# A change to a kernel

A Trainium2 kernel in raw Bass. Each change is traced through the code before it is run; then its result is given, and at the end why.

## The inputs

From the reference program:

~~~python
D_MODEL = 1024
BATCH = 1
SEQ = 1024
DEPTH = 2
DEC_BATCH = 1
DEC_SEQ = 32
PAST_LEN = 128
CHUNK = 64
N_META = 16
HEAD_DIM = 64
N_HEADS = 8
N_KV_HEADS = 2
N_GROUPS = N_HEADS // N_KV_HEADS
IDX_HEADS = 4
IDX_DIM = 64
ROT_DIM = HEAD_DIM // 4
ROPE_THETA = 500000.0
CONV_DIM = D_MODEL // 2
CONV_WIDTH = 3
D_FF = 4 * D_MODEL
TOPK_MAX = 256
Q_BLOCK = 128
EPS = 1e-6
Q_COLS = N_HEADS * HEAD_DIM
KV_COLS = N_KV_HEADS * HEAD_DIM
END_Q = Q_COLS
END_K = END_Q + KV_COLS
END_V = END_K + KV_COLS
END_IQ = END_V + IDX_HEADS * IDX_DIM
END_IK = END_IQ + IDX_DIM
END_IW = END_IK + IDX_HEADS
END_CB = END_IW + CONV_DIM
END_CC = END_CB + CONV_DIM
END_CX = END_CC + CONV_DIM
END_GA = END_CX + D_MODEL
D_IN = END_GA + D_MODEL
kernel_name = "hybrid_dsa_shortconv_stream_step"
_drawn_inputs = setup_inputs
def setup_inputs(seed: int = 0) -> dict:
    key = jax.random.key(seed)
    ks = jax.random.split(key, 16)
    f32 = jnp.float32
    def nrm(k, shape, scale):
        return jax.random.normal(k, shape, f32) * scale
    return {
        "x_prompt": nrm(ks[0], (BATCH, SEQ, D_MODEL), 1.0),
        "x_sample": nrm(ks[1], (DEC_BATCH, DEC_SEQ, D_MODEL), 1.0),
        "cache_k": nrm(ks[2], (DEPTH, DEC_BATCH, PAST_LEN, N_KV_HEADS, HEAD_DIM), 1.0),
        "cache_v": nrm(ks[3], (DEPTH, DEC_BATCH, PAST_LEN, N_KV_HEADS, HEAD_DIM), 1.0),
        "cache_kidx": nrm(ks[4], (DEPTH, DEC_BATCH, PAST_LEN, IDX_DIM), 1.0),
        "state_conv": nrm(ks[5], (DEPTH, DEC_BATCH, CONV_WIDTH - 1, CONV_DIM), 1.0),
        "meta_tokens": nrm(ks[6], (N_META, D_MODEL), 1.0),
        "norm_gains": 1.0 + nrm(ks[7], (DEPTH, 4, D_MODEL), 0.05),
        "w_in": nrm(ks[8], (DEPTH, D_MODEL, D_IN), D_MODEL ** -0.5),
        "conv_w": nrm(ks[9], (DEPTH, CONV_WIDTH, CONV_DIM), CONV_WIDTH ** -0.5),
        "w_attn_out": nrm(ks[10], (DEPTH, Q_COLS, D_MODEL), Q_COLS ** -0.5),
        "w_conv_out": nrm(ks[11], (DEPTH, CONV_DIM, D_MODEL), CONV_DIM ** -0.5),
        "w_o": nrm(ks[12], (DEPTH, D_MODEL, D_MODEL), D_MODEL ** -0.5),
        "w_up": nrm(ks[13], (DEPTH, D_MODEL, D_FF), D_MODEL ** -0.5),
        "w_down": nrm(ks[14], (DEPTH, D_FF, D_MODEL), D_FF ** -0.5),
    }
def setup_inputs(seed=0):
    import zlib
    import numpy as np
    out = dict(_drawn_inputs(seed))
    spreads = {}
    factors = {}
    for name, (base, spread) in spreads.items():
        noise = np.random.default_rng([zlib.crc32(name.encode()), seed]).standard_normal(out[name].shape)
        drawn = base * np.exp(spread * noise) if base else spread * noise
        out[name] = __import__('jax').numpy.asarray(drawn.astype(out[name].dtype))
    for name, factor in factors.items():
        out[name] = (out[name] * factor).astype(out[name].dtype)
    return out
~~~

## The kernel

This version passes the check below. Parts that the changes do not touch are left out, as marked.

~~~python
import numpy as np
import concourse.bass as bass
from concourse import mybir
from contextlib import ExitStack
F32, F32R, U32, BF16 = mybir.dt.float32, mybir.dt.float32r, mybir.dt.uint32, mybir.dt.bfloat16
I32 = mybir.dt.int32
ALU, ACT, AX = mybir.AluOpType, mybir.ActivationFunctionType, mybir.AxisListType
P = 128
D_MODEL, SEQ, DEPTH, DEC_SEQ, PAST = 1024, 1024, 2, 32, 128
CHUNK, N_META, HD, NH, NKV, NIDX, ROT = 64, 16, 64, 8, 2, 4, 16
CONV, D_FF, TOPK_P, TOPK_S, EPS = 512, 4096, 256, 40, 1e-6
GROUP = NH // NKV
# ... lines 13 to 19 left out
QWL = [n // 8 * 2 for n in TL]
# ... lines 21 to 25 left out
SPECIAL = SEQ // P
MS = N_META + DEC_SEQ
ORDER = [SPECIAL] + list(range(SPECIAL))
ROWS = [P] * SPECIAL + [MS]
# ... lines 30 to 75 left out
EXT = [N_META + P * (i + 1) for i in range(SPECIAL)] + [MS + PAST]
# ... lines 77 to 95 left out
def key_tiles(t):
    if t == SPECIAL:
        return [(0, SEQ, MS, SPECIAL), (MS, PAST0, PAST, SPECIAL + 1)]
    return [(N_META + P * j, P * j, P, j) for j in range(t + 1)] + [(0, META0, N_META, SPECIAL)]
# ... lines 100 to 106 left out
MT_AT = (DEC_SEQ, 0, 64)
NST = MT_AT[2] + N_META
NGRP = 9 * NKV
# ... lines 110 to 138 left out
def build(nc, d):
    ctx = ExitStack()
    with ctx:
        names = set()
        def sem(name):
            assert name not in names
            names.add(name)
            return ctx.enter_context(nc.semaphore(name))
# ... lines 147 to 157 left out
        def at(name, shape, dt, offset):
            return nc.alloc_sbuf_tensor_at(name, shape, dt, offset=offset)
# ... lines 160 to 165 left out
        r_q = region(10 * 256 * 4 + 2 * NCOL * 4)
        r_w = region(4 * 1024 * 4)
        X = at("X", [P, KT, T], F32, r_x)
# ... lines 169 to 178 left out
        def area(p, ra, rh):
# ... lines 180 to 186 left out
            return (put("WQ", [P, KT, 2, QC], F32R, ra),
# ... lines 188 to 202 left out
                    put("PA", [P, 2 * GROUP, LONG], F32, rk + 12288),
                    put("O2", [P, 2, 2, P], F32, rk + 12288 + 2 * GROUP * LONG * 4),
# ... lines 205 to 214 left out
        assert len(AREA[0][UNIT_SK]) == 8
        PB = at("PB", [P, GROUP, LONG], F32, r_x)
        assert GROUP * LONG <= SC_COLS
        def prob(PA, i, g):
            return PA[:, i % 3 * GROUP + g, :] if i % 3 < 2 else PB[:, g, :]
        V = at("V", [P, 10, NKV * HD], F32, r_q)
        IK = at("IK", [P, 2, NCOL], F32R, r_q + 10 * 256 * 4)
        SQ = at("SQ", [P, 2, T], F32, r_q)
        SS = at("SS", [P, T], F32, r_q + 2 * ROW)
        RS = at("RS", [P, T], F32, r_q + 3 * ROW)
        W = at("W", [P, 2, 2, KT, P], F32R, r_w)
        WF = ([at("WF%d" % i, [P, 2, HALF, P], F32R, r_w + 4096 * i) for i in range(4)]
              + [at("WF%d" % (4 + i), [P, 2, HALF, P], F32R, r_x + (o * T * 4 + 31) // 32 * 32) for i, o in enumerate((0, 1, 3))])
        WS = {f: at("WS%d" % f, [P, 2, HALF, P], F32, r_w + 4096 * f) for f in (2, 3)}
        S4F = at("S4F", [P, HALF, P], F32, r_x + (2 * T * 4 + 31) // 32 * 32)
        TB = [at("TB%d" % i, [P, HWM], F32, r_x + ((4 + i) * T * 4 + 31) // 32 * 32) for i in range(4)]
        DW = [at("DW%d" % i, [P, 2, UNITK, P], F32R, o)
              for i, o in enumerate((r_w, r_w + 2 * UCOLS * 4, r_q + 3 * ROW, r_q))]
        M1 = at("M1", [P, HWM], F32, r_q + 2 * ROW)
        U2 = at("U2", [P, HWM], F32, r_q + 2 * ROW + HWM * 4)
        U3 = at("U3", [P, HWM], F32, r_q + 4 * ROW)
        assert 2 * HWM * 4 <= ROW and 4 * ROW + HWM * 4 <= 10 * 256 * 4 + 2 * NCOL * 4
# ... lines 237 to 240 left out
        assert 3 * QC * 4 <= NBLK * P * 4 + 4384
        R0 = at("R0", [P, EXT[7]], F32, r_e)
        KH = at("KH", [P, 4, P], F32R, r_w + NBLK * P * 4 + 4384)
        assert NBLK * P * 4 + 4384 + 2048 <= 16384 and QC * 4 <= 4384 and EXT[7] <= QC
        r_m = r_x + SC_COLS * 4
        R1 = at("R1", [P, EXT[7]], F32, r_m)
        QH = at("QH", [P, NH, P], F32R, r_m + 4160)
        PR = at("PR", [P, 3, PAST], F32, r_q + 4 * NKV * HD * 4)
        assert 4160 + 4096 <= MB_COLS * 2 and 3 * PAST <= 4 * NKV * HD
# ... lines 250 to 263 stand in the diff
        RAW = own("RAW", [P, 2, QC], F32)
        DR = [RAW[:, 0, 0:UCOLS], RAW[:, 1, 0:UCOLS], at("DR2", [P, UCOLS], F32, r_q + 2 * ROW)[:, :],
              at("DR3", [P, UCOLS], F32, r_w + 4 * UCOLS * 4)[:, :]]
        assert 2 * UCOLS * 4 <= 2 * ROW and UCOLS * 4 <= ROW and 5 * UCOLS * 4 <= 16384
        assert 3 * ROW + 2 * UCOLS * 4 <= 10 * 256 * 4 + 2 * NCOL * 4
# ... lines 269 to 273 left out
        CST = own("CST", [P, sum(CONST_COLS.values())], F32)
# ... lines 275 to 287 left out
        LEAST = own("LEAST", [P, 3 * GROUP], F32)
        TAIL = own("TAIL", [P, GROUP], F32)
        DEN = own("DEN", [P, 3 * GROUP], F32)
        RDEN = own("RDEN", [P, 3 * GROUP], F32)
# ... lines 292 to 294 left out
        PS = ctx.enter_context(nc.psum_tensor("PS", [P, 8, 512], F32))
        def bank(b, n=3, l=0):
            return PS[:, b:b + n, 0:CWL[l]]
        def ch(ap):
            return ap.rearrange("p (c n) -> p c n", c=NCH)
        flat = PS[:, :, :].rearrange("p b n -> p (b n)")
# ... lines 301 to 325 left out
        mt_clear, vm_made, mt_hi, mt_made = sem("mt_clear"), sem("vm_made"), sem("mt_hi"), sem("mt_made")
# ... lines 327 to 330 left out
        cc_drained, conv_drained, conv_step = sem("cc_drained"), sem("conv_drained"), sem("conv_step")
        conv_hi, conv_lo, conv_out = sem("conv_hi"), sem("conv_lo"), sem("conv_out")
        conv_tap = sem("conv_tap")
        qs_in, ks_in = [sem("qs_in0"), sem("qs_in1"), sem("qs_in2")], [sem("ks_in%d" % i) for i in range(len(KEY_PARTS))]
        logit_done, masked, tail_masked = sem("logit_done"), sem("masked"), sem("tail_masked")
# ... lines 336 to 341 stand in the diff
        item_done, item_drained = sem("item_done"), sem("item_drained")
        sqc_made, sqc_added, sqd_made, sqd_added = (
            sem("sqc_made"), sem("sqc_added"), sem("sqd_made"), sem("sqd_added"))
        sumc_done, meanc_made, stdc_done, rsc_step, dnc_made, rsc_bcast, rsc_copied = (
            sem("sumc_done"), sem("meanc_made"), sem("stdc_done"), sem("rsc_step"), sem("dnc_made"),
# ... lines 347 to 364 left out
        N_TOP = {SPECIAL: TOPK_S // 8 * 2, 1: (EXT[1] - TOPK_P) // 8 * 2 + 3}
        N_TOPK = 8 + sum(N_TOP.values()) + 8 * 7 + 1 + len(SEARCHED) * (BITS + 1) + 4 + 2 * BITS
# ... lines 367 to 371 left out
        def slot(l, i):
            return PS[:, 2 * (i % 4):2 * (i % 4) + 2, 0:QWL[l]]
# ... lines 374 to 385 left out
            return l * len(SUMMED) + SUMMED.index(n) + 1
        STEPS = [(a, kv, kt) for a in range(9) for kv in range(NKV) for kt in range(len(key_tiles(ORDER[a])))]
        NU = len(STEPS)
        def rows_at(u):
# ... lines 390 to 395 stand in the diff
        block = ctx.enter_context(nc.Block())
        @block.sync
        def _(sp):
            sp.dma_start(X[:, 4:KT, side(0)], d["xT"][:, 4:KT, side(0)]).then_inc(x_in[0], 16)
            sp.dma_start(CST[:, :], d["consts"]).then_inc(inputs_in, 16)
            sp.wait_ge(x_in[0], 32)
            for l in range(DEPTH):
                for k in range(KT):
# ... lines 404 to 406 left out
                    if l == 0 and 2 <= k < 5:
                        sp.dma_start(RX[:, k - 2, :], d["w_qkv"][k]).then_inc(rx_in[k - 2], 16)
                        continue
                    if l == 0 and k == 5:
                        sp.dma_start(V[:, 9, :], d["past_v"][0]).then_inc(past_in, 16)
# ... lines 412 to 423 left out
                for n in range(NUNIT):
# ... lines 425 to 427 left out
                    elif n < 2:
                        sp.wait_ge(raw_split, l * NRAW + KT + S_DOWN + 2)
                    elif n == 2:
# ... lines 431 to 460 left out
        def _(g_):
# ... lines 462 to 464 left out
            def split(hi, lo, raw, count):
                one = ones[:, 0:1].broadcast_to(list(raw.shape))
                g_.tensor_tensor(hi, raw, one, ALU.mult).then_inc(hi_split, 1)
                g_.wait_ge(hi_split, count)
                g_.tensor_tensor(lo, raw, hi.bitcast(F32), ALU.subtract).then_inc(raw_split, 1)
            def wq_lo(l, k):
                WQ = AREA[l][0]
                g_.wait_ge(wq_hi, l * KT + k + 1)
                g_.tensor_tensor(WQ[:, k, 1, :], raw_q(l, k), WQ[:, k, 0, :].bitcast(F32), ALU.subtract)\
                  .then_inc(raw_split, 1)
            def edge_add(l, i, j):
# ... lines 476 to 481 left out
                else:
                    g_.wait_ge(sqe_added, n)
                    g_.tensor_tensor(S0[:, :], SQE[:, j % 2, :], S0[:, :], ALU.add).then_inc(sqe_added, 1)
            for k in range(KT):
                wq_lo(0, k)
            for l in range(DEPTH):
                (WQ, A, ALO, CU, CY, CB, CC, GS, WR, SQC, SQD, DNC, H, HN, KS, QS, PA, O2, WD, FB, FL, SK, TT, TF, WE) = AREA[l]
# ... lines 489 to 494 left out
                for s in range(2):
# ... lines 496 to 498 left out
                        g_.wait_ge(ks_stored, (l + 1) * 9 * 16)
                        g_.wait_ge(cache_out, (l + 1) * 9 * 16)
                    g_.wait_ge(raw_in[s], (l * (NRAW // 2) + KT // 2 + 2) * 16)
                    split(W[:, s, 0, :, :].rearrange("p k n -> p (k n)"),
# ... lines 503 to 509 stand in the diff
                            g_.wait_ge(raw_in[s], (l * (NRAW // 2) + KT // 2 + g + 1) * 16)
                            g_.wait_ge(slab_done, l * NDONE + g * 2 + s - 1 - other)
                            split(W[:, s, 0, :, :].rearrange("p k n -> p (k n)"),
                                  W[:, s, 1, :, :].rearrange("p k n -> p (k n)"),
                                  RAW[:, s, 0:KT * P], l * NSPLIT + g * 2 + s + 1 - before)
                split_slabs(2, S_WO // 2)
                for j in range(KT + 2):
                    i = S_WO + j
                    g_.wait_ge(raw_in[i % 2], (l * (NRAW // 2) + KT // 2 + i // 2 + 1) * 16)
                    if j == 0:
                        g_.wait_ge(slab_done, l * NDONE + S_WO - 1)
                        hi, lo = W[:, 0, 0, :, :], W[:, 0, 1, :, :]
                    elif j < KT:
                        g_.wait_ge(slab_done, l * NDONE + S_WO)
                        hi, lo = WR[:, j - 1, 0, :, :], WR[:, j - 1, 1, :, :]
                    else:
                        g_.wait_ge(item_done, l * len(ITEMS) + NCH)
                        g_.wait_ge(slab_done, l * NDONE + S_WO)
                        hi, lo = W[:, j - KT, 0, :, :], W[:, j - KT, 1, :, :]
                    split(hi.rearrange("p k n -> p (k n)"), lo.rearrange("p k n -> p (k n)"),
                          RAW[:, i % 2, 0:KT * P], l * NSPLIT + i + 1)
                for c in range(NCH):
                    for j in range(KT):
# ... lines 533 to 539 left out
                        else:
                            g_.wait_ge(sqd_added, i)
                            g_.tensor_tensor(ss, SQD[:, j % 2, 0:CWL[l]], ss, ALU.add).then_inc(sqd_added, 1)
# ... lines 543 to 545 left out
                def forms(g, first=False):
                    n = l * NSTR + g
                    i = (l * (NRAW // 2) + KT // 2 + (S_UP + NPLAIN) // 2 + g + 1) * 16
                    def lo(f, value, done):
                        g_.wait_ge(form_hi, n * NPROD + f + 1)
                        g_.tensor_tensor(WF[f][:, 1, :, :], value, WF[f][:, 0, :, :].bitcast(F32), ALU.subtract)\
# ... lines 552 to 554 left out
                    g_.tensor_tensor(S1F[:, :, :], a21, a22, ALU.add).then_inc(sum_made, 1)
                    lo(0, a11, form_made)
# ... lines 557 to 561 left out
                    g_.tensor_tensor(WS[2][:, 1, :, :], S1F[:, :, :], a11, ALU.subtract).then_inc(sum_made, 1)
# ... lines 563 to 566 left out
                    g_.tensor_tensor(S4F[:, :, :], a12, WS[2][:, 1, :, :], ALU.subtract).then_inc(sum_made, 1)
# ... lines 568 to 570 left out
                    g_.tensor_tensor(WS[3][:, 1, :, :], a21, a11, ALU.subtract).then_inc(sum_made, 1)
# ... lines 572 to 581 left out
                for n in range(NUNIT):
                    hi, lo = (DW[n % 4][:, w, :, :].rearrange("p k n -> p (k n)") for w in range(2))
                    g_.wait_ge(unit_hi, l * NUNIT + n + 1)
                    g_.tensor_tensor(lo, unit_value(l, n), hi.bitcast(F32), ALU.subtract).then_inc(unit_lo, 1)
                for j in range(KT):
                    i = S_DOWN + j
                    g_.wait_ge(raw_in[i % 2], (l * (NRAW // 2) + KT // 2 + i // 2 + 1) * 16)
                    if j == 0:
                        g_.wait_ge(unit_done, (l + 1) * NUNIT - 2)
                        hi, lo = W[:, 0, 0, :, :], W[:, 0, 1, :, :]
                    else:
                        g_.wait_ge(unit_done, (l + 1) * NUNIT)
                        hi, lo = WD[:, j - 1, 0, :, :], WD[:, j - 1, 1, :, :]
# ... lines 595 to 604 left out
                else:
                    g_.wait_ge(xt_edge[2], DEPTH * 16)
                    for j in TAIL_ROWS:
                        x = X[:, j, side(2, l)]
                        g_.wait_ge(edge_scaled, (l * NCH + 2) * KT + j + 1)
                        g_.tensor_tensor(x, x, XR[:, j, 0:CWL[l]], ALU.add).then_inc(x_tail, 1)
        @block.tensor
        def _(pe):
# ... lines 613 to 679 left out
            for l in range(DEPTH):
# ... lines 681 to 830 left out
                def logits(i, g):
                    a, kv = divmod(i, NKV)
                    t = ORDER[a]
                    m, k = ROWS[t], ROW_NO[i, g]
                    if kv == 0 and (i, g - 1) not in ROW_NO:
                        if a != 2 and a < 4:
                            part = (a + 1) // 2
                            pe.wait_ge(ks_in[part], (l + 1) * (32 if part == 1 else 16))
                        pe.wait_ge(qs_in[a % 3], (l * 3 + a // 3 + 1) * 16)
                    if k >= 2:
                        before, q = ROW_UNITS[k - 2]
                        if q < 0:
                            pe.wait_ge(tail_masked, (l * NKV + before % NKV + 1) * GROUP)
                        else:
                            pe.wait_ge(masked, (l * NGRP + before) * GROUP + q + 1)
                    c0 = 1024 * (k % 2) + SHIFT[t]
                    if g < 0:
                        units = [(q, N_META * q, 0, N_META) for q in range(GROUP)]
                    else:
                        units = [(g, dst, key, w) for dst, key, w in row_pieces(t)]
                    for q, dst, key, w in units:
                        for x in range(2):
                            last = nc.tensor.matmul(flat[0:m, c0 + dst:c0 + dst + w],
                                                    QS[:, a % 3, GROUP * kv + q, 0:m],
                                                    KS[:, 2 * kv + x, key:key + w],
                                                    start=(x == 0), stop=(x == 1))
                    last.then_inc(logit_done, 1)
                def turn_p(u):
                    a, kv, kt = STEPS[u]
                    t, i = ORDER[a], NKV * a + kv
                    m = ROWS[t]
                    dst, _, w, _ = key_tiles(t)[kt]
                    if u >= 2:
                        pe.wait_ge(pt_made, l * NU + u - 1)
                    if w == N_META:
                        pe.wait_ge(mt_made, (l * (NGRP - NKV) + i - NKV + 1) * 2)
                    for g in range(GROUP):
                        if kt == 0:
                            pe.wait_ge(p_ready, (l * NGRP + i) * GROUP + g + 1)
                        if w == N_META:
                            last = nc.tensor.transpose(PS[0:NST, 4 + u % 2, g * m:(g + 1) * m],
                                                       MT[0:m, i % 2, g, :].bitcast(F32), cst["ident"][0:m, 0:m])
                        else:
                            last = nc.tensor.transpose(PS[0:w, 4 + u % 2, g * m:(g + 1) * m],
                                                       prob(PA, i, g)[0:m, dst:dst + w], cst["ident"][0:m, 0:m])
                    last.then_inc(turned_p, 1)
                def values(u):
                    a, kv, kt = STEPS[u]
                    t = ORDER[a]
                    m = ROWS[t]
                    _, _, w, vt = key_tiles(t)[kt]
                    pe.wait_ge(pt_made, l * NU + u + 1)
# ... lines 883 to 904 stand in the diff
                        pe.wait_ge(masked, (l + 1) * NGRP * GROUP)
                        slab_in(l, S_MERGE + g * 2 + s)
                        pe.wait_ge(merge_drained, l * NMERGE + g * 2 + s + 1)
                        slab(l, g, s, 3, A, range(4, 8), signal=False, cw=CWL[l])
                        pe.wait_ge(o_hi, (l + 1) * 18)
                        pe.wait_ge(o_lo, (l + 1) * 18)
# ... lines 911 to 922 left out
                for n, (j, c) in enumerate(ITEMS):
                    if j == 0:
                        continue
# ... lines 926 to 1102 left out
        def _(act):
            def copy(out, in_):
                return nc.scalar.activation(out, in_, ACT.Copy)
# ... lines 1106 to 1127 left out
            def h_rows(l, i, js):
                H, HN = AREA[l][12:14]
                for j in js:
                    act.wait_ge(hn_made, (l * NCH + i) * KT + j + 1)
                    copy(H[:, 0, j, side(i)], HN[:, j, side(i)]).then_inc(hq_hi, 1)
            def wq_high(l, ks):
                for k in ks:
# ... lines 1135 to 1141 left out
                    copy(AREA[l][0][:, k, 0, :], raw_q(l, k)).then_inc(wq_hi, 1)
            def past(l):
# ... lines 1144 to 1147 left out
                act.dma_start(V[:, 9, :], d["past_v"][l:l + 1].rearrange("a p x n -> p (a x n)")).then_inc(past_in, 16)
                act.dma_start(PR[:, :, :], d["past_k"][l:l + 1].rearrange("a p x n -> p (a x) n")).then_inc(past_in, 16)
            def past_split(l):
                act.wait_ge(past_in, (l + 1) * 32)
                copy(IK[:, 0, KEY0 + PAST0:NCOL], PR[:, 0, :]).then_inc(past_hi, 1)
                copy(KH[:, 0:4:2, :], PR[:, 1:3, :]).then_inc(past_hi, 1)
            act.dma_start(X[:, 0:4, side(0)], d["xT"][:, 0:4, side(0)]).then_inc(x_in[0], 16)
            act.wait_ge(inputs_in, 16)
            copy(identr[:], cst["ident"][:]).then_inc(consts_ready, 1)
# ... lines 1157 to 1175 left out
            for l in range(DEPTH):
# ... lines 1177 to 1188 left out
                def copy_out(n):
# ... lines 1190 to 1197 left out
                    for b in range(3):
                        act.wait_ge(proj_done, nn * 3 + b + 1)
                        copy(SB[0:m, b * QG:(b + 1) * QG], PS[0:m, b, 0:QG]).then_inc(sb_copied, 1)
# ... lines 1201 to 1207 left out
                def stage(n):
# ... lines 1209 to 1216 left out
                    copy(ST[0:m, 0:12, 0:HD],
                         SB[0:m, 0:C_IK].rearrange("p (h c) -> p h c", c=HD)).then_inc(st_hi, 1)
                    for half in range(2):
                        copy(ST[0:m, 12:18:2, half * HD:(half + 1) * HD],
                             SB[0:m, C_IK:C_V].rearrange("p (h c) -> p h c", c=HD)).then_inc(st_hi, 1)
# ... lines 1222 to 1232 left out
                def cc_copy(j):
# ... lines 1234 to 1236 left out
                    copy(ch(CC[:, :]), bank(conv_bank(3 * j))).then_inc(cc_drained, 1)
# ... lines 1238 to 1253 left out
                for n, t in enumerate(ORDER):
# ... lines 1255 to 1279 left out
                    copy(KH[:, :, 0:m], PS[:, 3, :].rearrange("p (h n) -> p h n", h=4)[:, :, 0:m])\
# ... lines 1281 to 1290 left out
                def conv_hi_copy(j):
                    act.wait_ge(conv_drained, l * 8 + 2 * j + 2)
                    copy(A[:, 0, 4 + j, :], CB[:, :]).then_inc(conv_hi, 1)
# ... lines 1294 to 1300 left out
                def gate(g, s, rows):
# ... lines 1302 to 1306 left out
                    act.dma_start(rows, GS[:, s, 0:TL[l]]).then_inc(gates_stored[s], 16)
                def q_load(a):
                    m = ROWS[ORDER[a]]
                    act.dma_start(QS[:, a % 3, :, 0:m].bitcast(F32), d["qs_keep"][ORDER[a], :, :, 0:m])\
# ... lines 1311 to 1325 left out
                k_load(0)
                act.wait_ge(half_h, l * 2 + 2)
                q_load(0)
                k_load(1)
                gate(NGATE // 2 - 1, 1, d["gates"][NGATE - 1, :, 0:TL[l]])
# ... lines 1331 to 1336 stand in the diff
                    act.wait_ge(o_made, (l * 18 + i + 1) * 2)
                    copy(A[:, 0, 2 * kv:2 * kv + 2, t * P:t * P + m], O2[:, i % 2, :, 0:m]).then_inc(o_hi, 1)
                def exponent(i, g):
                    t, c = ORDER[i // NKV], i % 3 * GROUP + g
                    m, row = ROWS[t], prob(PA, i, g)[0:ROWS[t], 0:EXT[t]]
                    act.wait_ge(masked, (l * NGRP + i) * GROUP + g + 1)
                    nc.scalar.activation(row, row, ACT.Exp, bias=LEAST[0:m, c:c + 1], scale=-1.0,
                                         accum_out=DEN[0:m, c:c + 1]).then_inc(exp_done, 1)
                for g in range(GROUP):
                    exponent(0, g)
                behind = [(1, g) for g in range(GROUP)]
                i = 0
                for u, (a, kv, kt) in enumerate(STEPS):
                    t = ORDER[a]
                    m, w = ROWS[t], key_tiles(t)[kt][2]
# ... lines 1352 to 1369 stand in the diff
                def gate_load(i, s):
                    for buf, i0 in ((GA, 0), (GB, 8)):
                        act.dma_start(buf[:, s, 0:TL[l]], d["gates"][bass.ds(i0 + i, 1), :, 0:TL[l]]
                                      .rearrange("a p c -> p (a c)")).then_inc(gate_in[s], 16)
                def merge_tile(g, s, more):
                    n = l * NMERGE + g * 2 + s
                    act.wait_ge(merge_step, n + 1)
                    copy(H[:, 0, bass.ds(g * 2 + s, 1), 0:TL[l]].rearrange("p a n -> p (a n)"), MM[:, s, 0:TL[l]])\
# ... lines 1378 to 1382 left out
                act.wait_ge(pv_done, (l + 1) * NU)
# ... lines 1384 to 1389 left out
                for s in range(2):
                    n = l * NMERGE + NMERGE - 2 + s
                    act.wait_ge(merge_step, n + 1)
                    copy(H[:, 0, NMERGE - 2 + s, 0:TL[l]], MM[:, s, 0:TL[l]]).then_inc(m_hi, 1)
                def wo_item(n):
# ... lines 1395 to 1398 left out
                    nc.scalar.activation(SQC[:, n % 3, 0:CWL[l]], PS[:, n % 6, 0:CWL[l]], ACT.Square).then_inc(sqc_made, 1)
                    copy(X[:, j, c * CWL[l]:(c + 1) * CWL[l]], PS[:, n % 6, 0:CWL[l]]).then_inc(item_drained, 1)
# ... lines 1401 to 1404 left out
                def std_c(e):
                    mean_root(mid_no(l, e), PS[0:PIECE, 6, e * 3:e * 3 + 3])
                def rs_c(e):
                    c = EVENTS[e][1]
                    act.wait_ge(rsc_bcast, mid_no(l, e) + 1)
                    copy(RS[:, c * CWL[l]:(c + 1) * CWL[l]], PS[:, 7, 0:CWL[l]]).then_inc(rsc_copied, 1)
# ... lines 1411 to 1458 left out
                def t_high(i):
                    hw = 2 * QWL[l]
                    for k in range(HALF):
# ... lines 1462 to 1465 left out
                        copy(TT[:, i, 0, k, 0:hw], TF[:, i, 1, k, 0:hw]).then_inc(t_hi, 1)
# ... lines 1467 to 1485 left out
                def form_high(g, f, first=False):
# ... lines 1487 to 1498 left out
                    copy(WF[f][:, 0, :, :], value[f]).then_inc(form_hi, 1)
# ... lines 1500 to 1529 left out
                def form_first_high(kk):
                    k, cols = first_slot(l, kk)
                    if kk < NFORM - 1:
                        act.wait_ge(f_in[kk // HALF], (l * 7 + 1) * 16)
                        copy(H[:, 0, k, cols], HN[:, k, cols]).then_inc(f_hi, 1)
                    else:
                        act.wait_ge(up_sq, (l + 1) * NSQ - 3)
                        copy(H[:, 0, k, cols], SQ[:, 0, quad(l, 0)]).then_inc(f_hi, 1)
# ... lines 1538 to 1550 left out
                def form_highs(q, kks):
                    for kk in kks:
                        act.wait_ge(f_in[kk // HALF], (l * 7 + q + 1) * 16)
                        copy(FB[q % 2][:, 0, kk, 0:2 * QWL[l]], FL[q % 2][:, kk, 0:2 * QWL[l]]).then_inc(f_hi, 1)
                def unit_high(n):
# ... lines 1556 to 1570 left out
                    copy(DW[n % 4][:, 0, :, :].rearrange("p k n -> p (k n)"), unit_value(l, n)).then_inc(unit_hi, 1)
# ... lines 1572 to 1578 left out
                def a_high(j):
                    act.wait_ge(a_in[j // HALF], (l + 1) * 16)
                    copy(A[:, 0, j, 0:4 * QWL[l]], ALO[:, j, 0:4 * QWL[l]]).then_inc(a_hi, 1)
# ... lines 1582 to 1602 left out
                with act.Fori(0, GFORM) as g:
                    def rows(r_):
# ... lines 1605 to 1672 left out
                def down_square(m):
# ... lines 1674 to 1678 left out
                    nc.scalar.activation(PS[:, 4 + m % 2, 0:CWL[l]], X[:, j, side(i, l)], ACT.Square).then_inc(dsq_made, 1)
# ... lines 1680 to 1732 left out
        def _(dve):
            V_ = nc.vector
            def newton(q, dn):
# ... lines 1736 to 1742 left out
                V_.scalar_tensor_tensor(s, s, 0.5, r, ALU.mult, ALU.add).then_inc(rsc_step, 1)
# ... lines 1744 to 1752 left out
            def edge_add(l, i, j):
# ... lines 1754 to 1759 left out
                else:
                    dve.wait_ge(sqe_added, n)
                    V_.tensor_tensor(S0[:, :], S0[:, :], SQE[:, j % 2, :], ALU.add).then_inc(sqe_added, 1)
# ... lines 1763 to 1781 left out
            def hn_rows(l, i, js):
                H, HN = AREA[l][12:14]
                dve.wait_ge(rsc_bcast, edge_no(l, 0, i) + 1)
                def lo(j):
                    dve.wait_ge(hq_hi, (l * NCH + i) * KT + j + 1)
                    V_.tensor_tensor(H[:, 1, j, side(i)], HN[:, j, side(i)], H[:, 0, j, side(i)].bitcast(F32),
                                     ALU.subtract).then_inc(hq_lo, 1)
                for j in js:
                    V_.scalar_tensor_tensor(HN[:, j, side(i)], X[:, j, side(i)], cst["gain"][:, l * 32 + j:l * 32 + j + 1],
                                            PS[:, 7 if i == 2 else 6, 0:CW], ALU.mult, ALU.mult).then_inc(hn_made, 1)
# ... lines 1792 to 1796 left out
            def past_low(l):
                dve.wait_ge(past_hi, (l + 1) * 2)
                V_.tensor_tensor(IK[:, 1, KEY0 + PAST0:NCOL], PR[:, 0, :], IK[:, 0, KEY0 + PAST0:NCOL].bitcast(F32),
                                 ALU.subtract).then_inc(past_lo, 1)
                V_.tensor_tensor(KH[:, 1:4:2, :], PR[:, 1:3, :], KH[:, 0:4:2, :].bitcast(F32),
                                 ALU.subtract).then_inc(past_lo, 1)
            def add_item(l, n):
# ... lines 1804 to 1808 left out
                else:
                    if n != NCH:
                        dve.wait_ge(sqc_added, l * len(ITEMS) + n)
                    V_.tensor_tensor(ss, ss, SQC[:, n % 3, 0:CWL[l]], ALU.add).then_inc(sqc_added, 1)
            def inv_rms_c(l, e):
                newton(mid_no(l, e), DNC[0:PIECE, e % 2, :, :])
            def mid_rows(l, c, js):
# ... lines 1816 to 1819 left out
                def lo(j):
                    dve.wait_ge(h2_hi, i + j + 1)
                    V_.scalar_tensor_tensor(H[:, 1, j, cols], X[:, j, cols],
                                            cst["gain"][:, l * 32 + 16 + j:l * 32 + 17 + j],
                                            H[:, 0, j, cols].bitcast(F32), ALU.mult, ALU.subtract).then_inc(h2_lo, 1)
                for j in js:
# ... lines 1826 to 1831 left out
                    V_.tensor_tensor(X[:, j, cols], X[:, j, cols], HN[:, j, cols], ALU.add).then_inc(x_mid, 1)
# ... lines 1833 to 1846 left out
            for l in range(DEPTH):
                (WQ, A, ALO, CU, CY, CB, CC, GS, WR, SQC, SQD, DNC, H, HN, KS, QS, PA, O2, WD, FB, FL, SK, TT, TF, WE) = AREA[l]
                def rotate(n):
# ... lines 1850 to 1866 left out
                    V_.tensor_tensor(heads[:, :, 0:ROT], RT[0:m, 0, :, :], RT[0:m, 1, :, :],
                                     ALU.add).then_inc(roped, 1)
                def lo_parts(n):
# ... lines 1870 to 1874 left out
                    V_.tensor_tensor(ST[0:m, 0:12, HD:P], SB[0:m, 0:C_IK].rearrange("p (h c) -> p h c", c=HD),
                                     ST[0:m, 0:12, 0:HD].bitcast(F32), ALU.subtract).then_inc(st_lo, 1)
                    for half in range(2):
                        V_.tensor_tensor(ST[0:m, 13:18:2, half * HD:(half + 1) * HD],
                                         SB[0:m, C_IK:C_V].rearrange("p (h c) -> p h c", c=HD),
                                         ST[0:m, 12:18:2, 0:HD].bitcast(F32), ALU.subtract).then_inc(st_lo, 1)
                def add_scores(n, h):
# ... lines 1882 to 1893 left out
                    else:
                        dve.wait_ge(idx_added, l * 32 + 4 * j + h)
                        V_.scalar_tensor_tensor(row, src, w, row, ALU.mult, ALU.add).then_inc(idx_added, 1)
# ... lines 1897 to 1950 left out
                def conv_lo_part(j):
                    dve.wait_ge(conv_hi, l * 4 + j + 1)
                    V_.tensor_tensor(A[:, 1, 4 + j, :], CB[:, :], A[:, 0, 4 + j, :].bitcast(F32),
                                     ALU.subtract).then_inc(conv_lo, 1)
# ... lines 1955 to 1968 left out
                def kth_large(t, n):
                    m, e, copy = ROWS[t], EXT[t], RANK
# ... lines 1971 to 2048 left out
                kth_large(SPECIAL, TOPK_S)
# ... lines 2050 to 2055 left out
                for c, t in enumerate(RANKED):
                    make_mask(c, t)
                dve.wait_ge(mask0, (l + 1) * 2)
                assert k_[0] == N_TOPK, (k_[0], N_TOPK)
                def mask_row(i, g):
                    a = i // NKV
                    t, k = ORDER[a], ROW_NO[i, g]
                    m, c0, c = ROWS[t], 1024 * (k % 2) + SHIFT[t], i % 3 * GROUP + g
                    dve.wait_ge(logit_done, l * NROW + k + 1)
                    if i >= 3:
                        dve.wait_ge(turned_p, l * NU + ENDS[i - 3])
                    if g < 0:
                        for q in range(GROUP):
                            last = V_.tensor_tensor_reduce(
                                prob(PA, i, q)[0:m, 0:N_META], flat[0:m, c0 + N_META * q:c0 + N_META * (q + 1)],
                                MB[0:m, MB_OFF[t]:MB_OFF[t] + N_META], -HD ** -0.5, 3e38, ALU.add, ALU.min,
# ... lines 2072 to 2075 left out
                    lo, start = EXT[t] - w, 3e38
                    if lo:
                        dve.wait_ge(tail_masked, (l * NKV + i % NKV) * GROUP + g + 1)
                        start = TAIL[0:m, g:g + 1]
                    V_.tensor_tensor_reduce(prob(PA, i, g)[0:m, lo:lo + w], flat[0:m, c0:c0 + w],
                                            MB[0:m, MB_OFF[t] + lo:MB_OFF[t] + lo + w], -HD ** -0.5, start,
                                            ALU.add, ALU.min, LEAST[0:m, c:c + 1]).then_inc(masked, 1)
                def normalise(i, g):
                    t, c, n = ORDER[i // NKV], i % 3 * GROUP + g, (l * NGRP + i) * GROUP + g + 1
                    m, row_ = ROWS[t], prob(PA, i, g)[0:ROWS[t], 0:EXT[t]]
# ... lines 2086 to 2088 left out
                    V_.tensor_scalar(row_, row_, RDEN[0:m, c:c + 1], None, ALU.mult).then_inc(p_ready, 1)
                def outputs(i):
                    a, kv = divmod(i, NKV)
                    m = ROWS[ORDER[a]]
                    dve.wait_ge(pv_done, l * NU + ENDS[i])
# ... lines 2094 to 2099 stand in the diff
                def o_lo_part(i):
                    a, kv = divmod(i, NKV)
                    t, m = ORDER[a], ROWS[ORDER[a]]
                    dve.wait_ge(o_hi, l * 18 + i + 1)
                    V_.tensor_tensor(A[:, 1, 2 * kv:2 * kv + 2, t * P:t * P + m], O2[:, i % 2, :, 0:m],
                                     A[:, 0, 2 * kv:2 * kv + 2, t * P:t * P + m].bitcast(F32),
                                     ALU.subtract).then_inc(o_lo, 1)
                for g in range(GROUP):
                    mask_row(0, g)
                for g in range(GROUP):
                    mask_row(1, g)
                    normalise(0, g)
                dve.wait_ge(gates_stored[0], (l + 1) * 8 * 16 + 16)
                dve.wait_ge(gates_stored[1], (l + 1) * 8 * 16 + 16)
                V_.memset(A[:, :, 0:4, NTOK:T].bitcast(F32), 0.0).then_inc(pads_zero, 1)
                def meta_values():
# ... lines 2116 to 2125 stand in the diff
                    hi, again, lo = (slice(o, o + N_META) for o in MT_AT)
                    src = (PA[0:m, i % 3 * GROUP:(i % 3 + 1) * GROUP, 0:N_META] if i % 3 < 2
                           else PB[0:m, :, 0:N_META])
                    dve.wait_ge(p_ready, (l * NGRP + i + 1) * GROUP)
                    if i >= NKV + 2:
                        dve.wait_ge(turned_p, l * NU + ENDS[i - 2])
                    V_.tensor_copy(MT[0:m, i % 2, :, hi], src).then_inc(mt_hi, 1)
                    V_.tensor_copy(MT[0:m, i % 2, :, again], src).then_inc(mt_made, 1)
                    dve.wait_ge(mt_hi, n + 1)
                    V_.tensor_tensor(MT[0:m, i % 2, :, lo], src, MT[0:m, i % 2, :, hi].bitcast(F32), ALU.subtract)\
                        .then_inc(mt_made, 1)
                behind = [(1, g) for g in range(GROUP)]
                for u, (a, kv, kt) in enumerate(STEPS):
                    i, n, rows = NKV * a + kv, len(key_tiles(ORDER[a])), rows_at(u)
# ... lines 2140 to 2146 stand in the diff
                    behind = [(j, g) for j, g in rows if g >= 0]
                    if u == 0:
                        meta_values()
                    if kt == 0 and NKV <= i + 1 < NGRP:
                        meta_rows(i + 1)
                    if kt == min(2, n - 1) and i > 1:
                        o_lo_part(i - 2)
                outputs(9 * NKV - 1)
                o_lo_part(9 * NKV - 2)
                o_lo_part(9 * NKV - 1)
                with dve.Fori(0, NMERGE // 2) as g:
                    for s in range(2):
# ... lines 2159 to 2168 left out
                        V_.tensor_tensor(MM[:, s, 0:TL[l]], MA[:, 0:TL[l]], MBB[:, 0:TL[l]], ALU.add).then_inc(merge_step, 1)
                        dve.wait_ge(merge_step, n + 1)
                        dve.wait_ge(m_hi, n + 1)
                        V_.tensor_tensor(H[:, 1, bass.ds(g * 2 + s, 1), 0:TL[l]].rearrange("p a n -> p (a n)"),
                                         MM[:, s, 0:TL[l]],
                                         H[:, 0, bass.ds(g * 2 + s, 1), 0:TL[l]].bitcast(F32)
                                         .rearrange("p a n -> p (a n)"), ALU.subtract).then_inc(m_lo, 1)
# ... lines 2176 to 2193 left out
                def t_value(i, k):
                    hw = 2 * QWL[l]
                    t1, t2, to = (TF[:, j, 1, k, 0:hw] for j in (0, 1, i))
# ... lines 2197 to 2207 left out
                def t_low(i):
                    hw = 2 * QWL[l]
                    dve.wait_ge(t_hi, l * 16 + 4 * i + 4)
                    for k in range(HALF):
                        V_.tensor_tensor(TT[:, i, 1, k, 0:hw], TF[:, i, 1, k, 0:hw], TT[:, i, 0, k, 0:hw].bitcast(F32),
                                         ALU.subtract).then_inc(t_lo, 1)
# ... lines 2214 to 2238 left out
                def t_sums(g, i0, i1):
                    m, b = l * NFORM + g - GFORM, l * NSQ + NPLAIN + g * 4
                    for i in range(i0, i1):
                        one, two_ = ((SQ[:, 0, quad(l, 1)], SQ[:, 0, quad(l, 0)]), (SQ[:, 1, quad(l, 1)], TB[0][:, 0:2 * QWL[l]]),
# ... lines 2243 to 2247 left out
                        V_.tensor_tensor(TB[i][:, 0:2 * QWL[l]], one, two_, ALU.subtract).then_inc(t_made, 1)
                def first_low(kk):
                    k, cols = first_slot(l, kk)
                    dve.wait_ge(f_hi, l * 7 * NFORM + kk + 1)
                    V_.tensor_tensor(H[:, 1, k, cols], HN[:, k, cols] if kk < NFORM - 1 else SQ[:, 0, quad(l, 0)],
                                     H[:, 0, k, cols].bitcast(F32), ALU.subtract).then_inc(f_lo, 1)
                def products_out(g, b12, end=False):
# ... lines 2255 to 2279 left out
                    V_.tensor_tensor(slot(l, 1), slot(l, 1), part(M1), ALU.add).then_inc(up_step, 1)
                    scaled(0, 1, "s11")
                    product_done(2)
                    V_.tensor_tensor(part(U2), slot(l, 2), part(M1), ALU.add).then_inc(up_step, 1)
                    product_done(3)
                    made("u2")
                    V_.tensor_tensor(part(U3), slot(l, 3), part(U2), ALU.add).then_inc(up_step, 1)
                    lows(0, HALF)
                    product_done(4)
                    V_.tensor_tensor(part(M1), slot(l, 4), part(U2), ALU.add).then_inc(up_step, 1)
                    made("u3")
                    V_.tensor_tensor(slot(l, 4), slot(l, 4), part(U3), ALU.add).then_inc(up_step, 1)
# ... lines 2292 to 2295 left out
                    V_.tensor_tensor(slot(l, 5), slot(l, 5), part(M1), ALU.add).then_inc(up_step, 1)
# ... lines 2297 to 2299 left out
                    V_.tensor_tensor(slot(l, 6), slot(l, 6), part(U3), ALU.add).then_inc(up_step, 1)
# ... lines 2301 to 2321 left out
                def form_low(q, kks):
                    for kk in kks:
                        dve.wait_ge(f_hi, (l * 7 + q) * NFORM + kk + 1)
                        V_.tensor_tensor(FB[q % 2][:, 1, kk, 0:2 * QWL[l]], FL[q % 2][:, kk, 0:2 * QWL[l]],
                                         FB[q % 2][:, 0, kk, 0:2 * QWL[l]].bitcast(F32), ALU.subtract).then_inc(f_lo, 1)
                def a_low(j):
# ... lines 2328 to 2330 left out
                    V_.tensor_tensor(A[:, 1, j, 0:4 * QWL[l]], ALO[:, j, 0:4 * QWL[l]],
                                     A[:, 0, j, 0:4 * QWL[l]].bitcast(F32), ALU.subtract).then_inc(a_lo, 1)
                def quads_out(q, p):
# ... lines 2334 to 2344 left out
                    for r_, h in QUADS_OF[f]:
                        to = two(X[:, 2 * p + r_, quad(l, h)])
# ... lines 2347 to 2364 left out
                def down_add(n):
# ... lines 2366 to 2368 left out
                    V_.tensor_tensor(x, x, PS[:, n % 4, 0:CWL[l]], ALU.add).then_inc(ditem_drained, 1)
                def square_add(m):
# ... lines 2371 to 2377 left out
                    else:
                        dve.wait_ge(dsq_added, l * len(DOWNS) + m)
                        V_.tensor_tensor(acc, acc, sq, ALU.add).then_inc(dsq_added, 1)
# ... lines 2381 to 2443 left out
        both = _slab(np.concatenate([w_attn_out[l], w_conv_out[l]], 0))
# ... lines 2445 to 2488 left out
~~~

## The check

Each version is built for the chip and then run in the instruction-level simulator with its race detector on. The run must end, and the outputs must be finite and agree with the reference within bounds. A version can fail by a data race, a semaphore race, a deadlock, NaN or inf, wrong values, a read of memory that it has not written, or a refusal by the build. The simulator fills memory that was never written with NaN and refuses most reads of bytes that still belong to an earlier tile.

## Change 1, to the kernel above

~~~diff
--- before.py
+++ after.py
@@ -250,14 +250,14 @@
         PASS = at("PASS", [P, SC_COLS], BF16, r_q + 10 * 256 * 4)
         assert SC_COLS * 2 <= 2 * NKEY * 4
         RANK = at("RANK", [P, EXT[7]], F32, r_q + 10 * 256 * 4)
-        PT = at("PT", [P, 3, 512], F32, r_q + 10 * 256 * 4)
-        PTR = at("PTR", [P, 3, 512], F32R, r_q + 10 * 256 * 4)
+        PT = at("PT", [P, 4, 512], F32, r_q + 10 * 256 * 4)
+        PTR = at("PTR", [P, 4, 512], F32R, r_q + 10 * 256 * 4)
         r_f = r_q + 10 * NKV * HD * 4
         SQE = at("SQE", [P, 2, CW], F32, r_f)
         DND = at("DND", [P, 3, PIECE], F32, r_f + 2880)
         MT = at("MT", [P, 2, GROUP, NST], F32R, r_f)
-        VM = at("VM", [P, NKV * HD], F32R, r_f + 2 * GROUP * NST * 4)
-        assert 2 * GROUP * NST * 4 + NKV * HD * 4 <= 10 * (256 - NKV * HD) * 4
+        VM = at("VM", [P, 1 + NKV, NKV * HD], F32R, r_f + 2 * GROUP * NST * 4)
+        assert 2 * GROUP * NST * 4 + (1 + NKV) * NKV * HD * 4 <= 10 * (256 - NKV * HD) * 4
         S0 = at("S0", [P, CW], F32, r_q + 10 * 256 * 4 + 2048)
         S3 = [at("S3%d" % i, [P, CW], F32, r_q + 10 * 256 * 4 + i * NCOL * 4) for i in range(2)]
         assert 2880 + 3 * PIECE * 4 <= 10 * (256 - NKV * HD) * 4
@@ -336,6 +336,7 @@
         exp_done, rden_made, p_ready = sem("exp_done"), sem("rden_made"), sem("p_ready")
         turned_p, pt_made, pv_done = sem("turned_p"), sem("pt_made"), sem("pv_done")
         o_made, o_hi, o_lo = sem("o_made"), sem("o_hi"), sem("o_lo")
+        o_half = sem("o_half")
         pads_zero, mask0 = sem("pads_zero"), sem("mask0")
         gate_in = [sem("gate_in0"), sem("gate_in1")]
         half_done = sem("half_done")
@@ -390,6 +391,13 @@
             a, kv, kt = STEPS[u]
             n = len(key_tiles(ORDER[a]))
             return [(j, g) for j, g in ROW_UNITS if j == NKV * a + kv + 2 and min(max(g, 0), n - 1) == kt]
+        BATCHES = []
+        for _u, (_a, _kv, _kt) in enumerate(STEPS):
+            paired = _a >= 2 and _kt % 2 == 1 and key_tiles(ORDER[_a])[_kt][2] == P
+            if paired:
+                BATCHES[-1].append(_u)
+            else:
+                BATCHES.append([_u])
         ENDS = [u + 1 for u, (_, _, kt) in enumerate(STEPS) if u + 1 == NU or STEPS[u + 1][2] == 0]
         def raw_q(l, k):
             return RX[:, k - 2, :] if l == 0 and 2 <= k < 5 else RAW[:, k % 2, :]
@@ -503,7 +511,7 @@
                           W[:, s, 1, :, :].rearrange("p k n -> p (k n)"),
                           RAW[:, s, 0:KT * P], l * NSPLIT + 2 + s + 1)
                 g_.memset(MT[:, :, :, :].bitcast(F32), 0.0).then_inc(mt_clear, 1)
-                g_.memset(VM[:, :].bitcast(F32), 0.0).then_inc(mt_clear, 1)
+                g_.memset(VM[:, :, :].bitcast(F32), 0.0).then_inc(mt_clear, 1)
                 def split_slabs(g0, g1, other=0, before=0):
                     with g_.Fori(g0, g1) as g:
                         for s in range(2):
@@ -883,22 +891,29 @@
                     if kt == 0 and a > 0:
                         pe.wait_ge(o_made, (l * NGRP + NKV * (a - 1) + kv + 1) * 2)
                     if w == N_META:
-                        pe.wait_ge(vm_made, (l + 1) * 3)
-                        nc.tensor.matmul(PS[:, 6 + kv, 0:GROUP * m], VM[0:NST, :], PTR[0:NST, u % 3, 0:GROUP * m],
-                                         start=False, stop=True).then_inc(pv_done, 1)
+                        pe.wait_ge(vm_made, (l + 1) * 6)
+                        nc.tensor.matmul(PS[:, 6 + kv, 0:GROUP * m], VM[0:NST, 1 + kv if a >= 2 else 0, :],
+                                         PTR[0:NST, u % 4, 0:GROUP * m], start=False, stop=True).then_inc(pv_done, 1)
+                    elif a >= 2:
+                        h = kt % 2
+                        nc.tensor.matmul(PS[h * HD:(h + 1) * HD, 6 + kv, 0:GROUP * m], V[0:w, vt, kv * HD:(kv + 1) * HD],
+                                         PT[0:w, u % 4, 0:GROUP * m], start=(kt < 2), stop=False).then_inc(pv_done, 1)
                     else:
-                        nc.tensor.matmul(PS[:, 6 + kv, 0:GROUP * m], V[0:w, vt, :], PT[0:w, u % 3, 0:GROUP * m],
+                        nc.tensor.matmul(PS[:, 6 + kv, 0:GROUP * m], V[0:w, vt, :], PT[0:w, u % 4, 0:GROUP * m],
                                          start=(kt == 0), stop=(kt == len(key_tiles(t)) - 1)).then_inc(pv_done, 1)
                 for i, g in ROW_UNITS:
                     if i < 2:
                         logits(i, g)
                 turn_p(0)
-                for u in range(NU):
-                    for j, g in rows_at(u):
-                        logits(j, g)
-                    if u + 1 < NU:
-                        turn_p(u + 1)
-                    values(u)
+                for n, us in enumerate(BATCHES):
+                    for u in us:
+                        for j, g in rows_at(u):
+                            logits(j, g)
+                    if n + 1 < len(BATCHES):
+                        for u in BATCHES[n + 1]:
+                            turn_p(u)
+                    for u in us:
+                        values(u)
                 with pe.Fori(0, NMERGE // 2) as g:
                     for s in range(2):
                         pe.wait_ge(conv_lo, (l + 1) * 4)
@@ -1331,6 +1346,16 @@
                 q_load(1)
                 k_load(2)
                 q_load(2)
+                def half_of(kv, h, m):
+                    return PS[h * HD:(h + 1) * HD, 6 + kv, 0:GROUP * m].rearrange("p (g o m) -> p g o m", o=2, m=m)
+                def o_half_copy(i):
+                    a, kv = divmod(i, NKV)
+                    m = ROWS[ORDER[a]]
+                    act.wait_ge(pv_done, l * NU + ENDS[i])
+                    act.wait_ge(o_lo, l * 18 + i - 1)
+                    for odd in range(2):
+                        copy(O2[odd * HD:(odd + 1) * HD, i % 2, :, 0:m], half_of(kv, 1 - odd, m)[:, :, odd, :])\
+                            .then_inc(o_half, 1)
                 def o_hi_copy(i):
                     a, kv = divmod(i, NKV)
                     t, m = ORDER[a], ROWS[ORDER[a]]
@@ -1352,18 +1377,21 @@
                     if kv == 0 and kt == 0 and 0 < a < 7:
                         q_load(a + 2)
                     act.wait_ge(turned_p, l * NU + u + 1)
-                    if u >= 3:
-                        act.wait_ge(pv_done, l * NU + u - 2)
+                    if u >= 4:
+                        act.wait_ge(pv_done, l * NU + u - 3)
                     if w == N_META:
-                        copy(PTR[0:NST, u % 3, 0:GROUP * m], PS[0:NST, 4 + u % 2, 0:GROUP * m]).then_inc(pt_made, 1)
+                        copy(PTR[0:NST, u % 4, 0:GROUP * m], PS[0:NST, 4 + u % 2, 0:GROUP * m]).then_inc(pt_made, 1)
                     else:
-                        copy(PT[0:w, u % 3, 0:GROUP * m], PS[0:w, 4 + u % 2, 0:GROUP * m]).then_inc(pt_made, 1)
+                        copy(PT[0:w, u % 4, 0:GROUP * m], PS[0:w, 4 + u % 2, 0:GROUP * m]).then_inc(pt_made, 1)
+                    if kt == 1 and NKV * a + kv > 2 * NKV:
+                        o_half_copy(NKV * a + kv - 1)
                     for j, g in behind:
                         exponent(j, g)
                     behind = [(j, g) for j, g in rows_at(u) if g >= 0]
                     if i + 1 < len(ENDS) and u == ENDS[i + 1] + 1:
                         o_hi_copy(i)
                         i += 1
+                o_half_copy(NGRP - 1)
                 while i < 18:
                     o_hi_copy(i)
                     i += 1
@@ -2094,6 +2122,12 @@
                     if i > 1:
                         dve.wait_ge(o_lo, l * 18 + i - 1)
                     for odd in range(2):
+                        if a >= 2:
+                            dve.wait_ge(o_half, (l * (NGRP - 2 * NKV) + i - 2 * NKV) * 2 + 2)
+                            o = PS[odd * HD:(odd + 1) * HD, 6 + kv, 0:GROUP * m].rearrange("p (g o m) -> p g o m", o=2, m=m)
+                            to = O2[odd * HD:(odd + 1) * HD, i % 2, :, 0:m]
+                            V_.tensor_tensor(to, to, o[:, :, odd, :], ALU.add).then_inc(o_made, 1)
+                            continue
                         o = PS[kv * HD:(kv + 1) * HD, 6 + kv, 0:GROUP * m].rearrange("p (g o m) -> p g o m", o=2, m=m)
                         V_.tensor_copy(O2[odd * HD:(odd + 1) * HD, i % 2, :, 0:m], o[:, :, odd, :])\
                             .then_inc(o_made, 1)
@@ -2116,10 +2150,14 @@
                     hi, lo, again = (slice(o, o + N_META) for o in MT_AT)
                     dve.wait_ge(mt_clear, (l + 1) * 2)
                     dve.wait_ge(v_put, l * 9 + 1)
-                    V_.tensor_copy(VM[hi, :], V[DEC_SEQ:MS, SPECIAL, :]).then_inc(vm_made, 1)
-                    V_.tensor_copy(VM[again, :], V[DEC_SEQ:MS, SPECIAL, :]).then_inc(vm_made, 1)
-                    dve.wait_ge(vm_made, l * 3 + 2)
-                    V_.tensor_tensor(VM[lo, :], V[DEC_SEQ:MS, SPECIAL, :], VM[hi, :].bitcast(F32), ALU.subtract)\
+                    one = V[DEC_SEQ:MS, SPECIAL, :]
+                    each = one.rearrange("p (v d) -> p v d", v=NKV)
+                    for rows in (hi, again):
+                        V_.tensor_copy(VM[rows, 0, :], one).then_inc(vm_made, 1)
+                        V_.tensor_copy(VM[rows, 1:1 + NKV, 0:HD], each).then_inc(vm_made, 1)
+                    dve.wait_ge(vm_made, l * 6 + 4)
+                    V_.tensor_tensor(VM[lo, 0, :], one, VM[hi, 0, :].bitcast(F32), ALU.subtract).then_inc(vm_made, 1)
+                    V_.tensor_tensor(VM[lo, 1:1 + NKV, 0:HD], each, VM[hi, 1:1 + NKV, 0:HD].bitcast(F32), ALU.subtract)\
                         .then_inc(vm_made, 1)
                 def meta_rows(i):
                     m, n = ROWS[ORDER[i // NKV]], l * (NGRP - NKV) + i - NKV
@@ -2140,7 +2178,7 @@
                     for x in range(max(len(rows), len(behind), 1)):
                         if x < len(rows):
                             mask_row(*rows[x])
-                        if x == 0 and kt == 0 and i:
+                        if x == 0 and kt == 1 and i:
                             outputs(i - 1)
                         if x < len(behind):
                             normalise(*behind[x])
~~~

### Trace

1. Hunks in order.
 - `PT`/`PTR` grow from 3 to 4 slots of 512. `VM` grows to `[P, 1 + NKV, 128]`.
 - New semaphore `o_half`, and a `BATCHES` list of units.
 - Pool memset covers the larger `VM`.
 - PE `values`: `vm_made` threshold 6 per layer, and for `a >= 2` half-height outputs into banks 6/7. The main loop runs by batch.
 - ACT: new `o_half_copy`, PT slot `u % 4`, wait `u - 3`.
 - DVE: `outputs` adds onto `O2` for `a >= 2`. `meta_values` fills three `VM` planes. `outputs(i - 1)` moves from kt 0 to kt 1.

2. Space. PT now takes 4·2048 = 8192 bytes at `r_q + 10240`. The region has 2·NCOL·4 bytes there, and the keys alone number 1024+48+128 = 1200, so it holds at least 9600. MT is 2·4·80·4 = 2560 (NST = 80), VM 3·128·4 = 1536, total 4096 against 10·128·4 = 5120. Both fit.

3. Does the new part of VM (`r_f` + 3072..4096) land on live bytes? DND starts at `r_f + 2880`, so planes previously untouched are now covered. The Pool memset follows `g_.wait_ge(ks_stored, (l + 1) * 9 * 16)`: all nine tiles have been projected and stored, which needs every normalised column, hence all DND reads. PR ends at `r_q + 3584`, V at `r_q + 5120`. The MT memset beside it has the same ordering. PT slot 3 covers `r_q` 16384..18432, shared with IK, PASS, RS, `DW[2]`, `U3` and `S3[1]`. Its first write is at u=3, after `turned_p`, which follows `p_ready`, `masked` and the mask building. RS is written only after the merge, which needs `o_hi`.

4. VM contents. `hi` is rows 32..47, `lo` 0..15, `again` 64..79. Each plane 1+v gets kv head v in columns 0:64, with columns 64:128 zero from the memset. Increments: 2 per loop trip, two trips = 4, then 2 more = 6. The waits `l * 6 + 4` and `(l + 1) * 6` match. The subtraction inputs both start at partition 32, so the mixed-quadrant hazard does not arise. MT rows 32/0/64 hold hi/hi/lo against VM hi/lo/hi, the right three products.

5. Accumulation bits. For a=2, t=1: kt 0 writes partitions 0:64 with start, kt 1 writes 64:128 with start, kt 2 is meta with start=False over all 128. Could the second start wipe the first half's partial sum? The Trainium skill's PSUM page says the clear covers the bank times the 32-partition quadrants written, so quadrants 2-3 only. Bits for all columns 0:4m are set in both halves before meta. For a=8, kt 0..7 alternate and meta is kt 8; starts occur at 0 and 1 only. Meta adds zero to the upper half. The start partitions 0 and 64 are legal column tiles, and both use all rows, so this is not a row-tile collision.

6. Combination. `o_half_copy` puts half `1 - odd`, head parity `odd`, into `O2[odd half]`; DVE adds half `odd`, same parity, at the same start partition. The sum is half 0 plus half 1 for each parity. Groups 0..3 keep the full-width product and the `kv * HD` read. Only one PSUM input enters the DVE add.

7. Counts of `o_half`. ACT calls it at kt 1 for current group 5..17, giving i = 4..16, then 17 after the loop: 14 groups, 28 increments. DVE at i=4 waits 2, at i=17 waits 28; layer 1 adds 28. Single producer in order.

8. O2 reuse. Before writing slot i%2, ACT waits `o_lo` at `l * 18 + i - 1`, i.e. `o_lo_part(i - 2)` complete, which itself waited `o_hi` of i-2. Is that a cycle? For i=17 it needs o_lo(15); DVE issues it at group 17 kt 2, needing `o_hi_copy(15)`, which ACT issues at `ENDS[16] + 1`, group 17 kt 1. `o_half_copy(17)` comes after the loop. No cycle. For i=4 it needs o_lo(2), issued at group 4 kt 2 after o_hi(2) at group 4 kt 1, ahead of group 5.

9. Bank access. ACT reads bank 6+kv after `pv_done` at `ENDS[i]`. DVE reads the same bank only after both copies (`o_half`). PE's next kt 0 in that bank waits `o_made` of i-2, which implies both reads ended.

10. Batches. For a=2: [0,1],[2]. For a=3: [0,1],[2],[meta]. PE at [u,u+1] turns u+2 (wait: copy of u) and u+3 (copy of u+1). ACT copy of u+3 needs values(u-1), already issued in the previous batch. Slot reuse: copy u waits `pv_done` u-3, so values(u-4) finished with slot u%4. PSUM turn bank 4+u%2 is protected by `pt_made` u-1.

11. Cross-engine wait at a pair's kt 1. PE has issued meta of i-1 values and turned kt 0 and kt 1 in the preceding batch. ACT copies kt 1, then `o_half_copy(i-1)` is satisfiable. PE's logits for g=1 of group i+2 wait on masks of g=-1 or 0, which DVE makes in kt 0, where no `outputs` stands now. `mask_row` waits turned_p `ENDS[i-1]`, already turned. At kt 1 DVE masks g=1, then `outputs(i-1)` proceeds, then normalises.

12. Does moving `outputs` to kt 1 starve anyone? For groups 0..3, n=2 and kt 1 exists. `values` of group i kt 0 needs outputs(i-2), issued at group i-1 kt 1, after one mask whose logits PE issues before that point. `o_lo_part(i-2)` at kt 1 waits `o_hi_copy(i-2)`, whose `o_made` came one group earlier. When rows run out, `max(..., 1)` still gives x=0.

13. Early MT turning. Meta of group i needs `meta_rows(i)` at group i-1 kt 0. The rewrite of slot (i+1)%2 waits turned_p `ENDS[i-1]`, complete before group i. QS loads in slot (a+2)%3 follow exponents that imply the logits of a-1 ended.

14. Weighing: no count, slot or bank ordering came out wrong. The riskiest new access is ACT's write of O2 from banks 6/7 beside DVE's add; it is closed by `act.wait_ge(o_lo, l * 18 + i - 1)` and `dve.wait_ge(o_half, ...)`. What remains is the neighbours of PT slot 3 and VM. The forecast is a pass.

Verdict before the run: it passes the check (chance of passing: 82 in 100).

### Result

The version passed the check. It also gave the right result on a Trainium2 chip.

## Why change 1 passed

A near version failed with a data race:

~~~text
PsumBankConflict: PSUM bank conflict (core 0): DVE READ(PS) and the earlier Activation READ(PS) both use PSUM bank 6, partitions 0-31, and nothing orders them: the earlier instruction is Activation instruction #323 and engine DVE is only synchronized with Activation instructions through #322.
Prior Instruction I-16565 : ACT Activation out=[dt.float32@O20_75_set+32768:[[512, 64], [1, 256]]] in=[dt.float32@PS_set+3200:[[4096, 64], [256, 2], [1, 128]], 0, 1, 0] func=ActivationFunctionType.Copy  update:S[o_half]++1
[cut]
~~~

From that version to this one:

~~~diff
--- before.py
+++ after.py
@@ -2124,5 +2124,5 @@
                     for odd in range(2):
                         if a >= 2:
-                            dve.wait_ge(o_half, (l * (NGRP - 2 * NKV) + i - 2 * NKV) * 2 + odd + 1)
+                            dve.wait_ge(o_half, (l * (NGRP - 2 * NKV) + i - 2 * NKV) * 2 + 2)
                             o = PS[odd * HD:(odd + 1) * HD, 6 + kv, 0:GROUP * m].rearrange("p (g o m) -> p g o m", o=2, m=m)
                             to = O2[odd * HD:(odd + 1) * HD, i % 2, :, 0:m]
~~~

The riskiest place is two engines reading one output bank. For `a >= 2`, `o_half_copy` reads both halves of bank `6 + kv` on ACT, then `outputs` reads them on DVE. With `odd` 0, ACT reads partitions 64 to 127; with `odd` 1, it reads partitions 0 to 63. DVE's first add reads partitions 0 to 63. It must follow ACT's second copy, not only the copy that filled its `to`.

This version's wait ends in `* 2 + 2`, so both copies are complete before either add. The near version ended in `* 2 + odd + 1`: the data dependence through `O2` was met, but the first add could meet the second copy. The message fits: source offset 3200 is 3072 + 128, bank 6 with `odd` 1. Output offset 32768 is partition 64 at 512 elements each. DVE was synchronized through #322, and the unordered read was #323.

The rule comes from the message, and the Trainium skill's PSUM page agrees: two engines on one bank and 32-partition quadrant collide, read against read included. PE's later write into the bank waits on `o_made`.

The trace in hindsight. The forecast was right. Step 9 decided it, with step 7's count: 14 groups, 28 increments, waits from 2 to 28 per layer. Step 9 names the bank and says DVE reads "only after both copies", which is exactly what the near version lacked. One clause of step 11 is loose. `logits` waits on `ROW_UNITS[k - 2]`, so for `g=1` that is the mask of `g=-1` only where a group has a tail row. The `tail_masked` counts point to the last tile alone. In the other groups it is the previous group's `g=3` mask, never `g=0`, and DVE made it earlier, so the step's conclusion stands.

Step 2's region size, and step 3's claims about the ordering of DND reads, the RS writes and the other tensors beside PT slot 3 and VM, rested partly on left-out lines. The pass settles those doubts for the simulator's check, and the chip run gave the right result.

To carry over. When a combination is split between ScalarE and VectorE reads of one PSUM bank, compare the bank and 32-partition quadrants of every read pair. A wait that covers only the SBUF operand each instruction needs can leave two reads colliding.
